# A change to a kernel

A Trainium2 kernel in raw Bass. Each change is traced through the code before it is run; then its result is given, and at the end why.

## The inputs

From the reference program:

~~~python
D_MODEL = 1024
BATCH = 1
SEQ = 1024
DEPTH = 1
CHUNK = 64
LEFT_CHUNKS = 8
BAND = LEFT_CHUNKS + 1
CONV_WIDTH = D_MODEL // 2
CONV_GROUP = 64
CONV_GROUPS = CONV_WIDTH // CONV_GROUP
CONV_K = 3
HEAD_DIM = 64
N_HEADS = (D_MODEL - CONV_WIDTH) // HEAD_DIM
ATTN_WIDTH = N_HEADS * HEAD_DIM
MIX_WIDTH = CONV_WIDTH + ATTN_WIDTH
IN_COLS = 3 * CONV_WIDTH + 3 * ATTN_WIDTH
REL_CLIP = 128
REL_TABLE = (CHUNK - 1) + REL_CLIP + 1
D_FF = 4 * D_MODEL
EPS = 1e-6
NEG_INF = -1e30
kernel_name = "hybrid_conv_chunkattn_block"
_drawn_inputs = setup_inputs
def setup_inputs(seed: int = 0) -> dict:
    key = jax.random.key(seed)
    ks = jax.random.split(key, 16)
    f32 = jnp.float32
    nrm = lambda k, shp, sc: jax.random.normal(k, shp, f32) * sc
    gain = lambda k, shp: 1.0 + 0.01 * jax.random.normal(k, shp, f32)
    return {
        "x": jax.random.normal(ks[0], (BATCH, SEQ, D_MODEL), f32),
        "norm_mix_g": gain(ks[1], (DEPTH, D_MODEL)),
        "w_in": nrm(ks[2], (DEPTH, D_MODEL, IN_COLS), D_MODEL ** -0.5),
        "conv_w": nrm(ks[3], (DEPTH, CONV_K, CONV_WIDTH), CONV_K ** -0.5),
        "conv_b": nrm(ks[4], (DEPTH, CONV_WIDTH), 0.01),
        "q_norm_g": gain(ks[5], (DEPTH, HEAD_DIM)),
        "k_norm_g": gain(ks[6], (DEPTH, HEAD_DIM)),
        "rel_bias": nrm(ks[7], (DEPTH, N_HEADS, REL_TABLE), 0.1),
        "conv_out_g": gain(ks[8], (DEPTH, CONV_WIDTH)),
        "attn_out_g": gain(ks[9], (DEPTH, ATTN_WIDTH)),
        "w_out": nrm(ks[10], (DEPTH, MIX_WIDTH, D_MODEL), MIX_WIDTH ** -0.5),
        "norm_mlp_g": gain(ks[11], (DEPTH, D_MODEL)),
        "w_mlp_in": nrm(ks[12], (DEPTH, D_MODEL, D_FF), D_MODEL ** -0.5),
        "w_mlp_out": nrm(ks[13], (DEPTH, D_FF, D_MODEL), D_FF ** -0.5),
    }
def setup_inputs(seed=0):
    import zlib
    import numpy as np
    out = dict(_drawn_inputs(seed))
    spreads = {}
    factors = {'norm_mix_g': 3.826,
     'conv_b': 64.0,
     'q_norm_g': 8.0,
     'k_norm_g': 8.0,
     'conv_out_g': 58.037,
     'attn_out_g': 56.689,
     'norm_mlp_g': 36.648,
     'rel_bias': 5.814}
    for name, (base, spread) in spreads.items():
        noise = np.random.default_rng([zlib.crc32(name.encode()), seed]).standard_normal(out[name].shape)
        drawn = base * np.exp(spread * noise) if base else spread * noise
        out[name] = __import__('jax').numpy.asarray(drawn.astype(out[name].dtype))
    for name, factor in factors.items():
        out[name] = (out[name] * factor).astype(out[name].dtype)
    return out
~~~

## The kernel

This version passes the check below. Parts that the changes do not touch are left out, as marked.

~~~python
import concourse.bass as bass
from concourse import mybir
from contextlib import ExitStack
F32 = mybir.dt.float32
F32R = mybir.dt.float32r
ALU = mybir.AluOpType
ACT = mybir.ActivationFunctionType
AX = mybir.AxisListType
P = 128
SEQ = 1024
DM = 1024
FF = 4 * DM
CHUNK = 64
LEFT = 8
CW = DM // 2
# ... lines 16 to 21 left out
NT = SEQ // P
KD = DM // P
HALF = 512
NH2 = SEQ // HALF
NPAIR = CW // P
PAIR = P // HD
MAXB = LEFT * CHUNK // P + 1
BANDW = MAXB * P
UNITS = NT * PAIR
# ... lines 31 to 35 left out
PASSES = ((0, 0), (0, 1), (1, 0))
HI, LO = 0, 1
CBASE = {"q": 3 * CW, "k": 4 * CW, "v": 5 * CW, "C": CW, "H": 2 * CW, "B": 0}
ORDER = ("q", "k", "v", "C", "H", "B")
NW = len(ORDER)
NSLOT = 3
def build(nc, x, norm_mix_g, w_in, conv_w, conv_b, q_norm_g, k_norm_g, rel_bias,
          conv_out_g, attn_out_g, w_out, norm_mlp_g, w_mlp_in, w_mlp_out, out):
    ctx = ExitStack()
    with ctx:
        BASE = 16512
        KB = 1024
        RA, RB, RC, RD, RE = (BASE + KB * o for o in (0, 64, 96, 128, 192))
        def plan(at):
            cur = [at]
# ... lines 51 to 58 left out
        actT = nc.alloc_sbuf_tensor_at("actT", [P, 2, KD, SEQ], F32R, offset=RA)
        xin = nc.alloc_sbuf_tensor_at("xin", [P, NT, DM], F32, offset=RB)
        ymix = nc.alloc_sbuf_tensor_at("ymix", [P, NT, KD, P], F32, offset=RB)
        put, top = plan(RB)
        w1 = put("w1", [P, 2, 2, KD, P], F32R)
# ... lines 64 to 78 left out
        wo = nc.alloc_sbuf_tensor_at("wo", [P, KD, 2, DM], F32R, offset=RD)
# ... lines 80 to 82 left out
        wsl = put("wsl", [P, NSLOT, 2, KD, P], F32R)
# ... lines 84 to 93 left out
        woraw = nc.alloc_sbuf_tensor_at("woraw", [P, 2 * KD, SEQ], F32, offset=RA)
# ... lines 95 to 98 left out
        raw = put("raw", [P, 2, KD * P], F32)
# ... lines 100 to 102 left out
        prm_all = put("prm_all", [P, 6, NPAIR], F32)
# ... lines 104 to 109 left out
        negm = put("negm", [P, UNITS], F32)
        esum = put("esum", [P, UNITS], F32)
# ... lines 112 to 116 left out
        def col(t):
            c = (t + NT // 2) % NT * P
            return slice(c, c + P)
        W0, W1_, W2_, CB, CG, AG = range(6)
        PJ = ctx.enter_context(nc.psum_tensor("PJ", [P, 2, HALF], F32))
        SC = ctx.enter_context(nc.psum_tensor("SC", [P, 2 * HALF], F32))
        PT = ctx.enter_context(nc.psum_tensor("PT", [P, 2 * HALF], F32))
        OB = ctx.enter_context(nc.psum_tensor("OB", [P, HALF], F32))
        SS = ctx.enter_context(nc.psum_tensor("SS", [P, HALF], F32))
        UP, UQ = OB[:, 0:2 * P].rearrange("p (b c) -> p b c", b=2), OB[:, 2 * P:4 * P]
        MM2BANK = [SC[:, 0:HALF], SC[:, HALF:2 * HALF], PT[:, 0:HALF], PT[:, HALF:2 * HALF], OB[:, :], SS[:, :]]
# ... lines 128 to 132 left out
        ssx_done sdx_done rsx_done xs_done tr_done xhi_done xlo_done junk_done
        whi_done w_ready proj_done ones_done vt_done sc_done pt_done pv_done us_done uq_done oq_done ot_done
# ... lines 135 to 137 left out
        wohi_done wo_ready ymhi_done ym_ready mix_done hadd_done
        mm1_done mm2_done relu_done hsq_done hhi_done hlo_done acc_done
        """.split()
        s = {n: ctx.enter_context(nc.semaphore(n)) for n in names}
        PRIMED = 3
# ... lines 143 to 147 left out
        wor_in = [ctx.enter_context(nc.semaphore(f"wor_in{i}")) for i in range(KD)]
# ... lines 149 to 154 left out
        N_B = NPAIR * NW
        RAW_B = N_B // 2
        G = 2 * NW
# ... lines 158 to 161 left out
        def _(sp):
            def load_in(it, w, more=0):
                cols = bass.ds(it * P + (CBASE[ORDER[w]] + more * P), P)
                sp.dma_start(raw_k[:, w % 2], w_in_t[:, :, cols]).then_inc(raw_in[w % 2], 16)
# ... lines 166 to 171 left out
            for i, g in enumerate((q_norm_g, k_norm_g)):
# ... lines 173 to 181 left out
            with sp.Fori(1, NPAIR) as nxt:
# ... lines 183 to 185 left out
            for w in range(2, NW):
                sp.wait_ge(s["w_ready"], (NPAIR - 1) * NW + w - 1)
                load_in(NPAIR - 1, w)
            sp.wait_ge(s["proj_done"], PRIMED + (NPAIR - 1) * G + 9)
            for k in range(KD):
# ... lines 191 to 218 left out
        def _(pool):
# ... lines 220 to 223 left out
            with pool.Fori(0, NPAIR) as it:
                for w in range(NW):
                    sl = w % NSLOT
                    pool.wait_ge(raw_in[w % 2], it * (NW // 2 * 16) + 16 * (w // 2 + 1))
                    wait_alone(pool, s["proj_done"], it * G + (PRIMED + (w + 1 if w >= NSLOT else w - 2)))
                    nc.gpsimd.tensor_copy(wsl[:, sl, HI], raw_k[:, w % 2]).then_inc(s["whi_done"], 1)
                    pool.wait_ge(s["whi_done"], it * NW + (w + 1))
                    nc.gpsimd.tensor_tensor(wsl[:, sl, LO], raw_k[:, w % 2], wsl[:, sl, HI].bitcast(F32),
                                            ALU.subtract).then_inc(s["w_ready"], 1)
            pool.wait_ge(s["tr_done"], NT + NT // 2)
            with pool.Fori(0, NFB) as b:
                for j, (kind, f) in enumerate(D_ORDER):
                    pool.wait_ge(raw_in[j % 2], b * (ND // 2 * 16) + 16 * (RAW_B + j // 2 + 1))
                    if kind == "w1":
                        wait_alone(pool, s["mm1_done"], b * (2 * FT) + (PRIMED + 2 * f - 2))
                        hi, lo, src = w1[:, f % 2, HI], w1[:, f % 2, LO], raw_k[:, j % 2]
                    else:
                        wait_alone(pool, s["mm2_done"], b * (2 * NT) + 1)
                        hi, lo, src = w2[:, HI, f], w2[:, LO, f], raw[:, j % 2, :]
                    nc.gpsimd.tensor_copy(hi, src).then_inc(s["whi_done"], 1)
                    pool.wait_ge(s["whi_done"], b * ND + (N_B + j + 1))
                    nc.gpsimd.tensor_tensor(lo, src, hi.bitcast(F32), ALU.subtract).then_inc(s["w_ready"], 1)
        GROUPS = (("q", 0), ("k", 0), ("v", 0), ("q", 1), ("k", 1), ("v", 1),
                  ("C", 0), ("H", 0), ("B", 0), ("C", 1), ("H", 1), ("B", 1))
        QKGROUP = (0, 1, 3, 4)
        TURN = (-1, 0, 2, 3, 4, 6)
        OTURN = (5, 9)
        LAST_OTURN = 7
# ... lines 252 to 258 stand in the diff
            return n % 2 if n < 4 else 2
        def keys(u):
            return min(u // 2 + 1, MAXB)
        def score_at(u):
            return P if keys(u) == MAXB else 0
        @block.scalar
        def _(act):
            act.sem_inc(s["ss_read"], 2)
            act.dma_start(rb[:, :], rel_bias[0]).then_inc(s["rel_in"], 16)
            act.wait_ge(s["masks_ok"], 3)
            act.activation(osd[:, 0:1], eps[:, 0:1], ACT.Sqrt).then_inc(s["act_warm"], 1)
            def x_stats(t):
                act.wait_ge(x_in[t], 16)
                if t:
                    act.wait_ge(s["ssx_done"], t)
                act.activation(junk[:, :], xin[:, t, :], ACT.Square, accum_out=ssx[:, t:t + 1]).then_inc(s["ssx_done"], 1)
# ... lines 275 to 277 left out
            def x_hi(t):
                act.wait_ge(s["tr_done"], t + 1)
                act.activation(actT[:, HI, :, t * P:(t + 1) * P],
                               (SC, PT)[t % 2][:, :].rearrange("p (k c) -> p k c", c=P), ACT.Copy).then_inc(s["xhi_done"], 1)
# ... lines 282 to 288 left out
            def take(it, n):
# ... lines 290 to 292 left out
                act.wait_ge(s["proj_done"], it * G + (PRIMED + g + 1))
                act.activation(zs[:, n % 2], PJ[:, g % 2], ACT.Copy).then_inc(s["zs_done"], 1)
                squares(it, n, PJ[:, g % 2])
            def deviation(it, n):
                act.wait_ge(s["ones_done"], it * 6 + (n + 1))
                act.activation(sq[:, zbuf(n)], SS[:, :], ACT.Sqrt, bias=eps[:, 0:1], scale=1.0 / HD).then_inc(s["ss_read"], 1)
            def qk_hi(it, n):
                act.wait_ge(s["zn_done"], it * 4 + (n + 1))
                act.activation((qT, kT)[n % 2][:, HI, half(n // 2)], zs[:, n % 2], ACT.Copy).then_inc(s["hi_done"], 1)
            def v_copy(it, n):
                g = 2 + 3 * n
                act.wait_ge(s["proj_done"], it * G + (PRIMED + g + 1))
                act.activation(vT[:, :], PJ[:, g % 2], ACT.Copy).then_inc(s["vcopy_done"], 1)
            def v_hi(it, n):
                act.wait_ge(s["vt_done"], it * 2 + (n + 1))
                act.activation(V[:, 4 * n:4 * n + 4, :, HI],
                               PT[:, HALF:SEQ].rearrange("p (t a d) -> p t a d", t=4, a=PAIR), ACT.Copy
                               ).then_inc(s["vhi_done"], 1)
            def c_copy(it, n):
                g = 6 + 3 * n
                act.wait_ge(s["proj_done"], it * G + (PRIMED + g + 1))
                if n:
                    act.wait_ge(s["u_done"], it * 2 + 1)
                act.activation(cs[:, :], PJ[:, g % 2], ACT.Copy).then_inc(s["cs_done"], 1)
            def exps(it, u):
                L = P * keys(u)
                act.wait_ge(s["sm_done"], it * UNITS + (u + 1))
                act.activation(prob[:, u % 2, 0:L], prob[:, u % 2, 0:L], ACT.Exp, bias=negm[:, u:u + 1], scale=-1.0,
                               accum_out=esum[:, u:u + 1]).then_inc(s["exp_done"], 1)
            def pt_hi(it, u):
                L = P * keys(u)
                act.wait_ge(s["pt_done"], it * UNITS + (u + 1))
                act.activation(pT[:, HI, 0:L], PT[:, 0:L], ACT.Copy).then_inc(s["pthi_done"], 1)
# ... lines 326 to 328 left out
            def o_store(it, g):
                act.wait_ge(s["ot_done"], it * 2 + (g + 1))
                act.activation(ymix[:, 4 * g:4 * g + 4, bass.ds(it + NPAIR, 1), :].rearrange("p t o c -> p t (o c)"),
                               SS[:, :].rearrange("p (t c) -> p t c", c=P), ACT.Copy,
# ... lines 333 to 343 left out
            def ym_hi(t):
                act.activation(actT[:, HI, :, col(t)], ymix[:, t], ACT.Copy).then_inc(s["ymhi_done"], 1)
            def wo_hi(k):
                act.wait_ge(wor_in[k], 16)
                act.activation(wo[:, k, HI, :].rearrange("p (a c) -> p a c", a=2), woraw[:, 2 * k:2 * k + 2, 0:HALF], ACT.Copy
                               ).then_inc(s["wohi_done"], 1)
            def iteration(it, last):
                exps(it, 0)
                for u in range(UNITS):
                    if u + 1 < UNITS:
# ... lines 354 to 357 left out
                    if u == 1:
                        deviation(it, 2)
# ... lines 360 to 362 left out
                        qk_hi(it, 2)
                        v_copy(it, 1)
                    if u == 4:
                        deviation(it, 3)
                        v_hi(it, 1)
                    if u == 5:
                        c_copy(it, 0)
                    if u == 6:
                        qk_hi(it, 3)
                    if u == 9:
                        act.wait_ge(s["y_done"], it * 2 + 1)
                        squares(it, 4, zs[:, 2])
                    if u == 10:
                        o_dev(it, 0)
                        c_copy(it, 1)
                    if u == 11:
# ... lines 379 to 391 stand in the diff
                    bias_load(it + 1)
                    qk_hi(it + 1, 0)
                    deviation(it + 1, 1)
                    o_dev(it, 1)
                    v_copy(it + 1, 0)
                    qk_hi(it + 1, 1)
# ... lines 398 to 409 stand in the diff
                    wo_hi(4)
                    o_store(it, 1)
                    act.wait_ge(s["znc_done"], 2 * NPAIR)
# ... lines 413 to 419 stand in the diff
            x_hi(NT - 2)
            x_hi(NT - 1)
            take(0, 1)
            deviation(0, 0)
            qk_hi(0, 0)
            deviation(0, 1)
            v_copy(0, 0)
            act.wait_ge(s["skew_out"], 16)
            bias_load(0)
            v_hi(0, 0)
            qk_hi(0, 1)
            with act.Fori(0, NPAIR - 1) as it:
                iteration(it, False)
            iteration(NPAIR - 1, True)
# ... lines 434 to 440 stand in the diff
                act.activation(ymix[:, t].rearrange("p k c -> p (k c)"), h[:, t, :], ACT.Square,
                               accum_out=ssx[:, t:t + 1]).then_inc(s["ssx_done"], 1)
                act.wait_ge(s["ssx_done"], NT + t + 1)
                act.activation(sdx[:, t:t + 1], ssx[:, t:t + 1], ACT.Sqrt, bias=eps[:, 0:1],
                               scale=1.0 / DM).then_inc(s["sdx_done"], 1)
                if t + 2 < NT:
                    ym_hi(t + 2)
                if t >= 1:
                    hn_hi(t - 1)
            hn_hi(NT - 1)
            with act.Fori(0, NFB) as b:
                def h_relu(g):
                    act.wait_ge(s["mm1_done"], b * (2 * FT) + (PRIMED + g + 1))
                    act.activation(relu[:, g % 2], PJ[:, g % 2], ACT.Relu).then_inc(s["relu_done"], 1)
                def h_hi(g):
                    act.wait_ge(s["hsq_done"], b * (2 * FT) + (g + 1))
                    act.activation(hid[:, HI, g // 2, half(1 - g % 2)], hsq[:, g % 2], ACT.Copy
# ... lines 458 to 462 left out
        def _(dve):
            vec = nc.vector
            vec.memset(eps[:, :], EPS).then_inc(s["masks_ok"], 1)
            vec.memset(bias[0:HD, :, BANDW - CHUNK:BANDW], NEG).then_inc(s["masks_ok"], 1)
            vec.memset(bias[HD:P, :, 0:CHUNK], NEG).then_inc(s["masks_ok"], 1)
            vec.memset(ones[:, :].bitcast(F32), 0.0).then_inc(s["mask_set"], 1)
            dve.wait_ge(s["mask_set"], 1)
            vec.memset(ones[0:HD, 0:HD].bitcast(F32), 1.0).then_inc(s["mask_set"], 1)
            vec.memset(ones[HD:P, HD:P].bitcast(F32), 1.0).then_inc(s["mask_set"], 1)
            flat = BANDW - CLIP
            dve.wait_ge(s["rel_in"], 16)
            vec.tensor_copy(rev[:, 0:flat], rb[:, NTAB - 1:NTAB].broadcast_to([NHEAD, flat])).then_inc(s["rev_built"], 1)
            vec.tensor_copy(rev[:, flat:flat + NTAB - 1], rb[:, NTAB - 2::-1]).then_inc(s["rev_built"], 1)
            vec.tensor_copy(rev[:, flat + NTAB - 1:REVW],
                            rb[:, 0:1].broadcast_to([NHEAD, REVW - flat - NTAB + 1])).then_inc(s["rev_built"], 1)
            def x_scale(t):
                dve.wait_ge(s["sdx_done"], t + 1)
                vec.reciprocal(rsx[:, t:t + 1], sdx[:, t:t + 1]).then_inc(s["rsx_done"], 1)
# ... lines 481 to 488 stand in the diff
                x_scale(t)
                if t >= 2:
                    dve.wait_ge(s["xhi_done"], t - 1)
                    lo_part(t - 2, slice((t - 2) * P, (t - 1) * P))
            def squares_lo(it, n):
                dve.wait_ge(s["sqh_done"], it * 6 + (n + 1))
                vec.tensor_tensor(sql[:, n % 2], sq[:, zbuf(n)], sqh[:, n % 2].bitcast(F32), ALU.subtract
                                  ).then_inc(s["sql_done"], 1)
            def inverse(it, n, part=None, extra=0):
                b = zbuf(n)
                c = slice(0, HALF) if part is None else slice(part * (HALF // 2), (part + 1) * (HALF // 2))
                if part != 1:
                    dve.wait_ge(s["ss_read"], it * 8 + (TURN[n] + 3 + extra))
                op = vec.reciprocal(sq[:, b, c], sq[:, b, c])
                if part != 0:
                    op.then_inc(s["rs_done" if n < 4 else "rsc_done"], 1)
# ... lines 505 to 508 left out
            def qk_lo(it, n):
                dst = (qT, kT)[n % 2]
                dve.wait_ge(s["hi_done"], it * 4 + (n + 1))
                vec.tensor_tensor(dst[:, LO, half(n // 2)], zs[:, n % 2], dst[:, HI, half(n // 2)].bitcast(F32),
                                  ALU.subtract).then_inc(s["qklo_done"], 1)
            def conv_gate(it, n):
                g = 7 + 3 * n
                dve.wait_ge(s["proj_done"], it * G + (PRIMED + g + 1))
                dve.wait_ge(s["cs_done"], it * 2 + (n + 1))
                dve.wait_ge(s["halo_done"], it * 2 + (n + 1))
                vec.tensor_tensor(ub[:, 2:HALF + 2], PJ[:, g % 2], cs[:, :], ALU.mult).then_inc(s["u_done"], 1)
            def conv_tap(it, n, i):
                z = zs[:, 2]
                if i == 0:
# ... lines 523 to 526 left out
                    vec.tensor_scalar(z, ub[:, 2:HALF + 2], prm[:, W2_:W2_ + 1], prm[:, CB:CB + 1], ALU.mult, ALU.add
                                      ).then_inc(s["t1_done"], 1)
                if i == 1:
                    dve.wait_ge(s["t1_done"], it * 2 + (n + 1))
                    vec.scalar_tensor_tensor(z, ub[:, 1:HALF + 1], prm[:, W1_:W1_ + 1], z, ALU.mult, ALU.add
                                             ).then_inc(s["t2_done"], 1)
                if i == 2:
                    dve.wait_ge(s["t2_done"], it * 2 + (n + 1))
                    vec.scalar_tensor_tensor(z, ub[:, 0:HALF], prm[:, W0:W0 + 1], z, ALU.mult, ALU.add
# ... lines 536 to 539 left out
            def conv_out(it, n):
                g = 8 + 3 * n
                dve.wait_ge(s["proj_done"], it * G + (PRIMED + g + 1))
                vec.tensor_tensor(zs[:, 2], PJ[:, g % 2], zs[:, 2], ALU.mult).then_inc(s["y_done"], 1)
            def conv_scale(it, n):
                dve.wait_ge(s["rsc_done"], it * 2 + (n + 1))
                vec.scalar_tensor_tensor(ymix[:, 4 * n:4 * n + 4, bass.ds(it, 1), :].rearrange("p t o c -> p t (o c)"),
                                         zs[:, 2].rearrange("p (t c) -> p t c", c=P), prm[:, CG:CG + 1],
                                         sq[:, 2].rearrange("p (t c) -> p t c", c=P), ALU.mult, ALU.mult
                                         ).then_inc(s["znc_done"], 1)
            def v_lo(it, n):
                dve.wait_ge(s["vhi_done"], it * 2 + (n + 1))
                t = slice(4 * n, 4 * n + 4)
                vec.tensor_tensor(V[:, t, :, LO], PT[:, HALF:SEQ].rearrange("p (t a d) -> p t a d", t=4, a=PAIR),
                                  V[:, t, :, HI].bitcast(F32), ALU.subtract).then_inc(s["vlo_done"], 1)
            def scores(it, u):
                L = P * keys(u)
                wait_alone(dve, s["sc_done"], it * UNITS + (u + 1))
                c0 = score_at(u)
                vec.tensor_tensor_reduce(out=prob[:, u % 2, 0:L], in0=SC[:, c0:c0 + L], in1=bias[:, u % 2, BANDW - L:BANDW],
                                         scale=-1.0, scalar=3.0e38, op0=ALU.add, op1=ALU.min,
                                         accum_out=negm[:, u:u + 1]).then_inc(s["sm_done"], 1)
            def pt_lo(it, u):
                L = P * keys(u)
                dve.wait_ge(s["pthi_done"], it * UNITS + (u + 1))
                vec.tensor_tensor(pT[:, LO, 0:L], PT[:, 0:L], pT[:, HI, 0:L].bitcast(F32), ALU.subtract
                                  ).then_inc(s["ptlo_done"], 1)
            def u_sum(it, u):
                dve.wait_ge(s["pv_done"], it * UNITS + (u + 1))
                if u >= 2:
                    dve.wait_ge(s["uq_done"], it * UNITS + (u - 1))
                vec.tensor_reduce(uT[:, u % 2], UP.rearrange("p b c -> p c b"), AX.X, ALU.add
                                  ).then_inc(s["us_done"], 1)
            og = on[:, :, :].rearrange("p g (u d) -> p g u d", d=HD)
            def o_sum(it, j):
                dve.wait_ge(s["uq_done"], it * UNITS + 2 * (j + 1))
                vec.tensor_reduce(og[:, j // 4, 2 * (j % 4):2 * (j % 4) + 2], UQ.rearrange("p (u a d) -> p u d a", u=2, a=2),
                                  AX.X, ALU.add).then_inc(s["oq_done"], 1)
            def per_unit(a):
                return a[:, :].rearrange("p (u o) -> p u o", o=1).broadcast_to([P, 8, HD])
            def o_scale(it, g):
                dve.wait_ge(s["exp_done"], it * UNITS + 8 * (g + 1))
                vec.reciprocal(orl[:, :], esum[:, 8 * g:8 * g + 8]).then_inc(s["rl_done"], 1)
                dve.wait_ge(s["rl_done"], it * 2 + (g + 1))
                dve.wait_ge(s["oq_done"], it * (UNITS // 2) + 4 * (g + 1))
                vec.tensor_tensor(og[:, g], og[:, g], per_unit(orl), ALU.mult).then_inc(s["osc_done"], 1)
                dve.wait_ge(s["osc_done"], it * 2 + (g + 1))
                vec.tensor_tensor(osq[:, :], on[:, g], on[:, g], ALU.mult).then_inc(s["osq_done"], 1)
                dve.wait_ge(s["osq_done"], it * 2 + (g + 1))
                vec.tensor_reduce(oss[:, :], osq[:, :].rearrange("p (u d) -> p u d", d=HD), AX.X, ALU.add
                                  ).then_inc(s["oss_done"], 1)
            def o_norm(it, g):
                dve.wait_ge(s["osd_done"], it * 2 + (g + 1))
                vec.reciprocal(ors[:, :], osd[:, :]).then_inc(s["ors_done"], 1)
                dve.wait_ge(s["ors_done"], it * 2 + (g + 1))
                vec.tensor_tensor(og[:, g], og[:, g], per_unit(ors), ALU.mult).then_inc(s["on_done"], 1)
            def ym_lo(t):
                dve.wait_ge(s["ymhi_done"], t + 1)
                vec.tensor_tensor(actT[:, LO, :, col(t)], ymix[:, t], actT[:, HI, :, col(t)].bitcast(F32), ALU.subtract
                                  ).then_inc(s["ym_ready"], 1)
            def wo_lo(k):
                dve.wait_ge(s["wohi_done"], k + 1)
                vec.tensor_tensor(wo[:, k, LO, :].rearrange("p (a c) -> p a c", a=2), woraw[:, 2 * k:2 * k + 2, 0:HALF],
# ... lines 603 to 609 stand in the diff
                    inverse(it, 2, 0)
                if at == "2a":
                    inverse(it, 2, 1)
                if at == "2b":
                    qk_scale(it, 2)
                    squares_lo(it, 3)
                if at == "3b":
                    qk_lo(it, 2)
                if at == "4b":
                    inverse(it, 3, 0)
                if at == "5a":
                    inverse(it, 3, 1)
                if at == "5b":
                    qk_scale(it, 3)
                    v_lo(it, 1)
                if at == "6b":
                    qk_lo(it, 3)
                if at == "7a":
                    conv_gate(it, 0)
                if at == "7b":
                    conv_tap(it, 0, 0)
                    conv_tap(it, 0, 1)
                if at == "8a":
                    conv_tap(it, 0, 2)
                if at == "9a":
                    conv_out(it, 0)
                if at == "9b":
                    o_scale(it, 0)
                if at == "10a":
                    squares_lo(it, 4)
                if at == "10b":
                    o_norm(it, 0)
                if at == "11b":
                    inverse(it, 4, 0)
                if at == "12a":
# ... lines 645 to 667 stand in the diff
                vec.memset(ub[:, 0:2], 0.0).then_inc(s["halo_done"], 1)
                dve.wait_ge(s["bias_in"], it * 64 + 64)
                scores(it, 0)
                for u in range(UNITS):
                    if u % 2 and u >= 3:
                        o_sum(it, (u - 3) // 2)
                    if u + 1 < UNITS:
                        scores(it, u + 1)
                    if u >= 1:
                        u_sum(it, u - 1)
                    extras(it, f"{u}a", last)
                    pt_lo(it, u)
                    extras(it, f"{u}b", last)
                if not last:
                    inverse(it + 1, 0, 0)
                    u_sum(it, UNITS - 1)
                    squares_lo(it + 1, 1)
                    inverse(it + 1, 0, 1)
                    qk_scale(it + 1, 0)
                    o_sum(it, UNITS // 2 - 1)
                    o_scale(it, 1)
                    inverse(it + 1, 1)
                    qk_scale(it + 1, 1)
                    qk_lo(it + 1, 0)
                    o_norm(it, 1)
                    qk_lo(it + 1, 1)
# ... lines 694 to 713 stand in the diff
                dve.wait_ge(s["xhi_done"], t + 1)
                lo_part(t, slice(t * P, (t + 1) * P))
# ... lines 716 to 723 stand in the diff
            qk_lo(0, 0)
            v_lo(0, 0)
            qk_lo(0, 1)
            with dve.Fori(0, NPAIR - 1) as it:
                iteration(it, False)
            iteration(NPAIR - 1, True)
            for t in range(NT):
                dve.wait_ge(xr_in[t], 16)
                for a in range(2):
                    if t == NT - 1 and a == 1:
# ... lines 734 to 740 stand in the diff
                    dve.wait_ge(s["g_again"], 16)
                dve.wait_ge(s["sdx_done"], NT + t + 1)
                vec.reciprocal(rsx[:, t:t + 1], sdx[:, t:t + 1]).then_inc(s["rsx_done"], 1)
                dve.wait_ge(s["rsx_done"], NT + t + 1)
                vec.scalar_tensor_tensor(ymix[:, t].rearrange("p k c -> p (k c)"), h[:, t, :], rsx[:, t:t + 1], gB[:, :],
# ... lines 746 to 754 stand in the diff
                    vec.scalar_tensor_tensor(hsq[:, g % 2], PJ[:, g % 2], 0.0, relu[:, g % 2], ALU.max, ALU.mult
                                             ).then_inc(s["hsq_done"], 1)
                def h_lo(g):
                    dve.wait_ge(s["hhi_done"], b * (2 * FT) + (g + 1))
                    c = half(1 - g % 2)
                    vec.tensor_tensor(hid[:, LO, g // 2, c], hsq[:, g % 2], hid[:, HI, g // 2, c].bitcast(F32),
                                      ALU.subtract).then_inc(s["hlo_done"], 1)
                for g in range(2 * FT):
                    h_square(g)
                    h_lo(g)
                for m in range(2 * NT):
                    t, a = m // 2, m % 2
                    dve.wait_ge(s["mm2_done"], b * (2 * NT) + (m + 2))
                    vec.tensor_tensor(h[:, t, half(a)], MM2BANK[2 * (t % 3) + a], h[:, t, half(a)], ALU.add
                                      ).then_inc(s["acc_done"], 1)
        @block.tensor
        def _(pe):
            mm = nc.tensor.matmul
            pe.sem_inc(s["proj_done"], PRIMED)
            pe.sem_inc(s["mm1_done"], PRIMED)
            pe.wait_ge(s["consts"], 2)
            def x_transpose(t):
# ... lines 777 to 779 left out
                bank = (SC, PT)[t % 2]
                for k in range(KD):
                    last = nc.tensor.transpose(bank[:, k * P:(k + 1) * P], xin[:, t, k * P:(k + 1) * P], ident[:, :])
                last.then_inc(s["tr_done"], 1)
            def group_product(it, g, r, first=False):
                kind, hf = GROUPS[g]
                w, k, (a, b) = ORDER.index(kind), r // 3, PASSES[r % 3]
                if r == 0:
                    if hf == 0:
# ... lines 789 to 798 left out
                last = mm(PJ[:, g % 2], wsl[:, w % NSLOT, a, k], actT[:, b, k, half(hf)],
                          start=(r == 0), stop=(r == 3 * KD - 1))
                if r == 3 * KD - 1:
                    last.then_inc(s["proj_done"], 1)
            def sum_squares(it, n, extra=0):
                pe.wait_ge(s["sql_done"], it * 6 + (n + 1))
                pe.wait_ge(s["ss_read"], it * 8 + (TURN[n] + 2 + extra))
                mm(SS[:, :], ones[:, :], sqh[:, n % 2], start=True, stop=False)
                mm(SS[:, :], ones[:, :], sql[:, n % 2], start=False, stop=True).then_inc(s["ones_done"], 1)
            def score(it, u):
# ... lines 809 to 813 left out
                if u:
                    pe.wait_ge(s["sm_done"], it * UNITS + u)
                at = score_at(u)
                k0 = (t - nb + 1) * P - at
                for c0, c1 in ((at, min(HALF, at + nb * P)), (HALF, at + nb * P)):
                    if c0 < c1:
                        for n, (a, b) in enumerate(PASSES):
                            last = mm(SC[:, c0:c1], qT[hp, a, t * P:(t + 1) * P], kT[hp, b, k0 + c0:k0 + c1],
                                      start=(n == 0), stop=(n == 2))
                last.then_inc(s["sc_done"], 1)
            def prob_transpose(it, u):
                pe.wait_ge(s["exp_done"], it * UNITS + (u + 1))
                if u == 8:
                    pe.wait_ge(s["vlo_done"], it * 2 + 2)
                if u:
                    pe.wait_ge(s["ptlo_done"], it * UNITS + u)
                for j in range(keys(u)):
                    last = nc.tensor.transpose(PT[:, j * P:(j + 1) * P], prob[:, u % 2, j * P:(j + 1) * P], ident[:, :])
                last.then_inc(s["pt_done"], 1)
            def prob_v(it, u):
                t, hh = u // 2, u % 2
                nb = keys(u)
                pe.wait_ge(s["ptlo_done"], it * UNITS + (u + 1))
                if u == 0:
                    pe.wait_ge(s["vlo_done"], it * 2 + 1)
                if u % 2 == 0 and u:
                    pe.wait_ge(s["oq_done"], it * (UNITS // 2) + u // 2)
                for j in range(nb):
                    last = mm(UP,
                              V[:, t - nb + 1 + j, hh].rearrange("p a d -> p (a d)"), pT[:, :, j * P:(j + 1) * P],
                              start=(j == 0), stop=(j == nb - 1))
                last.then_inc(s["pv_done"], 1)
            def u_transpose(it, u):
                pe.wait_ge(s["us_done"], it * UNITS + (u + 1))
                nc.tensor.transpose(UQ[:, u % 2 * P:(u % 2 + 1) * P], uT[:, u % 2], ident[:, :]).then_inc(s["uq_done"], 1)
            def o_transpose(it, g, turn):
                pe.wait_ge(s["on_done"], it * 2 + (g + 1))
                pe.wait_ge(s["ss_read"], it * 8 + (turn + 2))
# ... lines 852 to 857 stand in the diff
                    last = nc.tensor.transpose(PT[:, HALF + t * P:HALF + (t + 1) * P], vT[:, t * P:(t + 1) * P], ident[:, :])
                last.then_inc(s["vt_done"], 1)
            def iteration(it, last):
                n = 0
                def fill(count):
                    nonlocal n
                    for m in range(n, n + count):
                        g = NLEAD + m // (3 * KD)
                        group_product(it + g // G, g % G, m % (3 * KD))
                    n += count
                def extras(at):
                    if at == "1a":
                        sum_squares(it, 2)
                    if at == "4a":
                        sum_squares(it, 3)
                    if at == "4b":
                        v_transpose(it, 1)
                    if at == "10b":
# ... lines 876 to 885 stand in the diff
                    if u >= 2:
                        u_transpose(it, u - 2)
                    if u + 1 < UNITS:
                        score(it, u + 1)
                    fill(count // 2)
                    extras(f"{u}a")
                    if u >= 1:
                        prob_v(it, u - 1)
                    prob_transpose(it, u)
                    fill(count - count // 2)
                    extras(f"{u}b")
                if not last:
                    rest = REST + 4 * 3 * KD - n
                    fill(rest - 54)
                    u_transpose(it, UNITS - 2)
                    prob_v(it, UNITS - 1)
                    fill(6)
                    u_transpose(it, UNITS - 1)
                    fill(12)
                    sum_squares(it + 1, 1)
                    fill(18)
                    v_transpose(it + 1, 0)
                    fill(12)
                    o_transpose(it, 1, OTURN[1])
# ... lines 910 to 917 stand in the diff
            pe.wait_ge(s["xlo_done"], 4)
            for g in (0, 1):
                for r in range(3 * KD):
                    if r in (8, 16):
                        x_transpose(4 + 2 * g + r // 16)
                    group_product(0, g, r, first=True)
                if g:
                    sum_squares(0, 0, 1)
            for r in range(3 * KD):
                group_product(0, 2, r)
            sum_squares(0, 1, 1)
            pe.wait_ge(s["xlo_done"], NT)
            for r in range(3 * KD):
                group_product(0, 3, r)
                if r == 10:
                    v_transpose(0, 0)
# ... lines 934 to 968 stand in the diff
            with pe.Fori(0, NFB) as b:
                for g in range(2 * FT):
                    f = g // 2
                    if g % 2 == 0:
                        pe.wait_ge(s["w_ready"], b * ND + (N_B + D_ORDER.index(("w1", f)) + 1))
                    if g >= 2:
                        pe.wait_ge(s["hsq_done"], b * (2 * FT) + (g - 1))
                    for k in range(KD):
                        for n, (x0, x1) in enumerate(PASSES):
                            last = mm(PJ[:, g % 2], w1[:, f % 2, x0, k], actT[:, x1, k, half(1 - g % 2)],
                                      start=(k == 0 and n == 0), stop=(k == KD - 1 and n == 2))
                    last.then_inc(s["mm1_done"], 1)
                def mm2(t, a, f):
                    for n, (x0, x1) in enumerate(PASSES):
                        last = mm(MM2BANK[2 * (t % 3) + a], hid[:, x0, f, col(t)], w2[:, x1, f, half(a)],
                                  start=(f == 0 and n == 0), stop=(f == FT - 1 and n == 2))
                    if f == FT - 1:
                        last.then_inc(s["mm2_done"], 1)
# ... lines 987 to 1016 left out
~~~

## The check

Each version is built for the chip and then run in the instruction-level simulator with its race detector on. The run must end, and the outputs must be finite and agree with the reference within bounds. A version can fail by a data race, a semaphore race, a deadlock, NaN or inf, wrong values, a read of memory that it has not written, or a refusal by the build. The simulator fills memory that was never written with NaN and refuses most reads of bytes that still belong to an earlier tile. The race detector takes semaphore waits and drains, with what follows from them, as order. Queue order serves between TensorE's matmuls and transposes, except in the row-tile case below; on another engine it does not order a compute instruction's write after an earlier compute instruction's read, whatever the distance. It also counts as data races, when nothing orders them, two engines on one PSUM bank and 32-partition quadrant, reads included; two matmuls from different row tiles of one tiling mode into one bank and quadrant; and two Pool instructions in which different Q7 cores both read or both write the same 16 partitions, the cores being counted from each operand's start partition. A wait on an engine's compute instruction covers its earlier compute instructions. Most reads of SBUF or PSUM bytes last written under another tensor's name are refused, padding included.

## Change 1, to the kernel above

~~~diff
--- before.py
+++ after.py
@@ -252,7 +252,7 @@
         NLEAD = 4
         REST = (G - NLEAD) * 3 * KD
         FILL = (15,) * 12 + (12,) * 4
-        FILL_LAST = (13,) * 14 + (10, 0)
+        FILL_LAST = (14,) * 13 + (10, 0, 0)
         def half(n):
             return slice(n * HALF, (n + 1) * HALF)
         def zbuf(n):
@@ -379,13 +379,17 @@
                         deviation(it, 4)
                     if u == 12:
                         o_store(it, 0)
-                    if u == (14 if last else 13):
+                    if u == 13:
                         act.wait_ge(s["y_done"], it * 2 + 2)
                         squares(it, 5, zs[:, 2])
                     if u == 14 and not last:
                         take(it + 1, 0)
-                    if u == 15 and not last:
+                    if u == 15:
                         deviation(it, 5)
+                    if u == 14 and last:
+                        act.wait_ge(s["proj_done"], PRIMED + NPAIR * G)
+                        ym_hi(0)
+                        wo_hi(0)
                 if not last:
                     deviation(it + 1, 0)
                     take(it + 1, 1)
@@ -398,12 +402,9 @@
                     v_hi(it + 1, 0)
                     o_store(it, 1)
                 else:
-                    act.wait_ge(s["proj_done"], PRIMED + NPAIR * G)
-                    ym_hi(0)
-                    wo_hi(0)
+                    ym_hi(1)
                     wo_hi(1)
                     wo_hi(2)
-                    deviation(it, 5)
                     act.wait_ge(s["pv_done"], NPAIR * UNITS)
                     wo_hi(3)
                     o_dev(it, 1)
@@ -413,7 +414,6 @@
                     act.activation(osd[:, 0:1], eps[:, 0:1], ACT.Copy).then_inc(s["mix_done"], 1)
                     for k in range(5, KD):
                         wo_hi(k)
-                    ym_hi(1)
             act.wait_ge(s["rev_out"], 16)
             act.dma_start(skewd, bass.AP(revd.tensor, VARY, [[REVW, NHEAD], [0, P], [1, SKEW]])).then_inc(s["skew_out"], 16)
             take(0, 0)
@@ -434,7 +434,7 @@
             def hn_hi(t):
                 act.wait_ge(s["tr_done"], NT + t + 1)
                 act.activation(actT[:, HI, :, col(t)],
-                               (SC, PT)[t % 2][:, :].rearrange("p (k c) -> p k c", c=P), ACT.Copy).then_inc(s["xhi_done"], 1)
+                               (PT, SC)[t % 2][:, :].rearrange("p (k c) -> p k c", c=P), ACT.Copy).then_inc(s["xhi_done"], 1)
             for t in range(NT):
                 act.wait_ge(s["hadd_done"], 2 * t + 2)
                 act.wait_ge(s["ym_ready"], t + 1)
@@ -481,8 +481,8 @@
                 dve.wait_ge(s["rsx_done"], t + 1)
                 vec.scalar_tensor_tensor(xin[:, t, :], xin[:, t, :], rsx[:, t:t + 1], gB[:, :],
                                          ALU.mult, ALU.mult).then_inc(s["xs_done"], 1)
-            def lo_part(t, cols):
-                vec.tensor_tensor(actT[:, LO, :, cols], (SC, PT)[t % 2][:, :].rearrange("p (k c) -> p k c", c=P),
+            def lo_part(t, cols, banks=(SC, PT)):
+                vec.tensor_tensor(actT[:, LO, :, cols], banks[t % 2][:, :].rearrange("p (k c) -> p k c", c=P),
                                   actT[:, HI, :, cols].bitcast(F32), ALU.subtract).then_inc(s["xlo_done"], 1)
             dve.wait_ge(s["g_in"], 16)
             for t in range(NT):
@@ -603,7 +603,6 @@
                                   wo[:, k, HI, :].rearrange("p (a c) -> p a c", a=2).bitcast(F32), ALU.subtract
                                   ).then_inc(s["wo_ready"], 1)
             def extras(it, at, last):
-                gate1, tap1, tap23, out1, lo5 = ("12b", "13a", "13b", "14b", "15a") if last else ("11b", "12b", "13a", "13b", "14a")
                 if at == "0b":
                     squares_lo(it, 2)
                 if at == "1b":
@@ -645,23 +644,27 @@
                     inverse(it, 4, 1)
                 if at == "12b":
                     conv_scale(it, 0)
-                if at == gate1:
+                if at == "11b":
                     conv_gate(it, 1)
-                if at == tap1:
+                if at == "12b":
                     conv_tap(it, 1, 0)
-                if at == tap23:
+                if at == "13a":
                     conv_tap(it, 1, 1)
                     conv_tap(it, 1, 2)
-                if at == out1:
+                if at == "13b":
                     conv_out(it, 1)
-                if at == lo5:
+                if at == "14a":
                     squares_lo(it, 5)
-                if not last:
-                    if at == "15a":
+                if at == "14b" and last:
+                    ym_lo(0)
+                if at == "15a":
+                    if last:
+                        wo_lo(0)
+                    else:
                         squares_lo(it + 1, 0)
-                    if at == "15b":
-                        inverse(it, 5)
-                        conv_scale(it, 1)
+                if at == "15b":
+                    inverse(it, 5)
+                    conv_scale(it, 1)
             def iteration(it, last):
                 dve.wait_ge(s["ss_read"], it * 8 + 4)
                 vec.tensor_copy(prm[:, :], prm_all[:, :, bass.ds(it, 1)].rearrange("p a o -> p (a o)")).then_inc(s["prm_ready"], 1)
@@ -694,20 +697,15 @@
                     v_lo(it + 1, 0)
                 else:
                     u_sum(it, UNITS - 1)
-                    ym_lo(0)
-                    wo_lo(0)
+                    ym_lo(1)
                     wo_lo(1)
                     wo_lo(2)
                     o_sum(it, UNITS // 2 - 1)
                     o_scale(it, 1)
                     wo_lo(3)
                     o_norm(it, 1)
-                    wo_lo(4)
-                    inverse(it, 5)
-                    conv_scale(it, 1)
-                    for k in range(5, KD):
+                    for k in range(4, KD):
                         wo_lo(k)
-                    ym_lo(1)
             dve.wait_ge(s["masks_ok"], 3)
             squares_lo(0, 0)
             for t in (NT - 2, NT - 1):
@@ -716,8 +714,8 @@
             dve.wait_ge(s["prm_in"], 16 * 10)
             vec.tensor_scalar(gqk[:, 0:1], gqk[:, 0:1], HD ** -0.5, None, ALU.mult).then_inc(s["prm_g"], 1)
             dve.wait_ge(s["prm_g"], 1)
+            squares_lo(0, 1)
             inverse(0, 0, extra=1)
-            squares_lo(0, 1)
             qk_scale(0, 0)
             inverse(0, 1, extra=1)
             qk_scale(0, 1)
@@ -734,7 +732,7 @@
                         dve.wait_ge(s["mm2_done"], 1)
                     else:
                         dve.wait_ge(s["proj_done"], PRIMED + G * NPAIR + 2 * t + a + 1)
-                    vec.tensor_tensor(h[:, t, half(a)], PJ[:, a], h[:, t, half(a)], ALU.add).then_inc(s["hadd_done"], 1)
+                    vec.tensor_tensor(h[:, t, half(a)], SC[:, half(a)] if t == 1 else PJ[:, a], h[:, t, half(a)], ALU.add).then_inc(s["hadd_done"], 1)
                 if t + 2 < NT:
                     ym_lo(t + 2)
                 if t == 0:
@@ -746,9 +744,9 @@
                                          ALU.mult, ALU.mult).then_inc(s["xs_done"], 1)
                 if t >= 1:
                     dve.wait_ge(s["xhi_done"], NT + t)
-                    lo_part(t - 1, col(t - 1))
+                    lo_part(t - 1, col(t - 1), (PT, SC))
             dve.wait_ge(s["xhi_done"], 2 * NT)
-            lo_part(NT - 1, col(NT - 1))
+            lo_part(NT - 1, col(NT - 1), (PT, SC))
             with dve.Fori(0, NFB) as b:
                 def h_square(g):
                     dve.wait_ge(s["relu_done"], b * (2 * FT) + (g + 1))
@@ -852,6 +850,20 @@
                 for t in range(4):
                     last = nc.tensor.transpose(SS[:, t * P:(t + 1) * P], on[:, g, t * P:(t + 1) * P], ident[:, :])
                 last.then_inc(s["ot_done"], 1)
+            def w_out_products(t, hf, k):
+                for n, (a, b) in enumerate(PASSES):
+                    last = mm(SC[:, half(hf)] if t == 1 else PJ[:, hf], actT[:, a, k, col(t)], wo[:, k, b, half(hf)],
+                              start=(k == 0 and n == 0), stop=(k == KD - 1 and n == 2))
+                if k == KD - 1:
+                    last.then_inc(s["mm2_done" if t == NT - 1 and hf else "proj_done"], 1)
+            def w_out_both(k, tiles=(0, 1)):
+                for t in tiles:
+                    if k == 0:
+                        pe.wait_ge(s["ym_ready"], t + 1)
+                    if t == 0:
+                        pe.wait_ge(s["wo_ready"], k + 1)
+                    for hf in range(2):
+                        w_out_products(t, hf, k)
             def v_transpose(it, n):
                 pe.wait_ge(s["vcopy_done"], it * 2 + (n + 1))
                 for t in range(4):
@@ -876,10 +888,10 @@
                         sum_squares(it, 4)
                     if at == "11b":
                         o_transpose(it, 0, OTURN[0])
-                    if at == "14b" and not last:
+                    if at == "14b":
                         sum_squares(it, 5)
-                    if at == "15b":
-                        sum_squares(*((it, 5) if last else (it + 1, 0)))
+                    if at == "15b" and not last:
+                        sum_squares(it + 1, 0)
                 score(it, 0)
                 for u in range(UNITS):
                     count = (FILL_LAST if last else FILL)[u]
@@ -910,8 +922,16 @@
                     fill(6)
                 else:
                     assert n == REST
+                    w_out_both(0, (0,))
                     u_transpose(it, UNITS - 2)
                     prob_v(it, UNITS - 1)
+                    w_out_both(0, (1,))
+                    w_out_both(1)
+                    u_transpose(it, UNITS - 1)
+                    for k in range(2, KD):
+                        w_out_both(k)
+                        if k == 4:
+                            o_transpose(it, 1, LAST_OTURN)
             for t in range(4):
                 x_transpose(t)
             pe.wait_ge(s["mask_set"], 3)
@@ -934,35 +954,22 @@
             with pe.Fori(0, NPAIR - 1) as it:
                 iteration(it, False)
             iteration(NPAIR - 1, True)
-            def w_out_products(t, hf, k):
-                for n, (a, b) in enumerate(PASSES):
-                    last = mm(PJ[:, hf], actT[:, a, k, col(t)], wo[:, k, b, half(hf)],
-                              start=(k == 0 and n == 0), stop=(k == KD - 1 and n == 2))
-                if k == KD - 1:
-                    last.then_inc(s["mm2_done" if t == NT - 1 and hf else "proj_done"], 1)
             def h_transpose(t):
                 pe.wait_ge(s["xs_done"], NT + t + 1)
                 if t >= 2:
                     pe.wait_ge(s["xlo_done"], NT + t - 1)
-                bank = (SC, PT)[t % 2]
+                bank = (PT, SC)[t % 2]
                 for k in range(KD):
                     last = nc.tensor.transpose(bank[:, k * P:(k + 1) * P], ymix[:, t, k, :], ident[:, :])
                 last.then_inc(s["tr_done"], 1)
-            pe.wait_ge(s["ym_ready"], 1)
-            for k in range(KD):
-                pe.wait_ge(s["wo_ready"], k + 1)
-                for hf in range(2):
-                    w_out_products(0, hf, k)
-                if k == 0:
-                    u_transpose(NPAIR - 1, UNITS - 1)
-                if k == 3:
-                    o_transpose(NPAIR - 1, 1, LAST_OTURN)
-            for t in range(1, NT):
+            for t in range(2, NT):
                 pe.wait_ge(s["ym_ready"], t + 1)
                 for hf in range(2):
-                    pe.wait_ge(s["hadd_done"], 2 * t - 1 + hf)
+                    pe.wait_ge(s["hadd_done"], 2 * t - 1 + hf if t > 2 else 1 + hf)
                     for k in range(KD):
                         w_out_products(t, hf, k)
+                if t == 2:
+                    h_transpose(0)
                 h_transpose(t - 1)
             h_transpose(NT - 1)
             pe.wait_ge(s["xlo_done"], 2 * NT)
~~~

### Trace

**1. Hunks in order.**
- `FILL_LAST`: (14)×13, 10, 0, 0. This spreads the last iteration's projection matmuls on PJ.
- ACT `iteration`: `squares(it, 5)` moves to u=13 and `deviation(it, 5)` to u=15 for both forms. `ym_hi(0)` and `wo_hi(0)` move to u=14 of the last form, and `ym_hi(1)` moves right after its loop.
- `hn_hi` and `lo_part`: banks swap to (PT, SC).
- DVE `extras`: one schedule for conv half 1, with `ym_lo(0)` at 14b, `wo_lo(0)` at 15a, and `inverse(5)`/`conv_scale(1)` at 15b. The tail is reordered.
- DVE prologue: `squares_lo(0, 1)` goes before `inverse(0, 0)`.
- DVE residual add: t=1 reads SC.
- PE: `w_out_products` moves up. `w_out_both` interleaves tiles 0 (PJ) and 1 (SC), `sum_squares(5)` sits at 14b, and the later loop starts at t=2.

**2. Fill counts.** 14·13+10 = 192 and REST = 8·24 = 192, so `assert n == REST` holds. Group g ends at n = 24(g−3). Group 9 (C1) ends at 144, in the first half of u=10 (140+7). Group 10 (H1) ends at 168, at the end of u=11. Group 11 (B1) ends at 192, at the end of u=13. Does any consumer wait too early? `c_copy(it, 1)` is at ACT u=10. `conv_gate(it, 1)` is at DVE 11b, after `pt_lo(11)`, and `prob_transpose(11)` precedes the second half of the fill, so PE can reach 168. `conv_out(it, 1)` at 13b likewise waits only for PE's second fill of u=13. Group 10 starts in u=10 on PJ 0, last read by `conv_out(it, 0)` at 9a. Group 11 starts in u=12 on PJ 1, last read by `c_copy` at u=10. No cycle appears. The r==0 waits are left out.

**3. SS turns.** `sum_squares(it, 5)` waits `ss_read` at it·8+8, the turn after `o_transpose(it, 0)` (turn 5), whose reader is `o_store(it, 0)` at ACT u=12. PE stands at 14b, DVE `squares_lo(5)` at 14a, and ACT `squares(5)` at u=13 behind `y_done` it·2+2. `deviation(5)` at u=15 waits `ones_done` it·6+6 and raises the ninth value. `inverse(5)` wants TURN 6+3 = 9, and `o_transpose(…, LAST_OTURN)` wants 7+2 = 9. These values agree. `sq[:, 2]` is rewritten by `squares(5)` only after `y_done`, which covers the `conv_scale(it, 0)` read at 12b.

**4. `ym_hi(0)` at u=14: are its inputs complete and its outputs free?** It reads `ymix[:, 0]`, whose conv columns come from `conv_scale(·, 0)`. The `y_done` wait at ACT u=13 is met by DVE 13b, after 12b, so those are covered. The attention columns come from ACT's own `o_store(it, 0)` at u=12, and queue order alone would not serve. However, 13b follows `pt_lo(13)`, which waits `pthi_done`. `pt_hi(13)` must stand before the `y_done` wait, since otherwise the non-last form would never finish, and it stands after u=12's `o_store`. The chain returns to ACT and orders the write before the read. Its output is `actT` columns 512–639; `proj_done` ≥ PRIMED+NPAIR·G covers all projection reads. `woraw[..., 0:HALF]` uses only columns 0–511 of the same 64 KiB.

**5. `wo_hi(0)` at u=14.** `wo[:, 0]` is 8 KiB at RD. `wsl` takes 24 KiB, equal to `wo` slices 0–2, and the `proj_done` wait frees it, while slice 3 still waits `pv_done`. Lines 80–82 are left out, so `wsl` starting exactly at RD is not visible; the printed waits fit it. `wor_in[0]` comes from a DMA issued after group 8 ends, so it does not depend on the tail.

**6. DVE and PE in the tail: a cycle?**
- DVE 14b `ym_lo(0)` waits ACT u=14, whose added `proj_done` wait needs only PE u=13. 15a `wo_lo(0)` waits `wohi_done` 1.
- PE then runs `w_out_both(0, (0,))` with `ym_ready` 1 and `wo_ready` 1, then `u_transpose(14)` and `prob_v(15)`.
- DVE `u_sum(15)` waits `pv_done`, then does `ym_lo(1)`, `wo_lo(1)`, `wo_lo(2)`. PE k=0 tile 1 takes `ym_ready` 2 and k=1 takes `wo_ready` 2, then `u_transpose(15)`.
- `o_sum(7)` and `o_scale(1)` follow, then `wo_lo(3)`. ACT does `wo_hi(3)` (after `pv_done`), `o_dev(1)`, `wo_hi(4)`. DVE does `o_norm(1)` and `wo_lo(4)`. PE k=4 has `wo_ready` 5, then `o_transpose`.
- ACT `o_store(1)` precedes `wo_hi(5)`, and PE needs `wo_ready` 6 only at k=5, after `o_transpose`.

Every wait points backward, so this ends.

**7. Does the earlier final `znc_done` weaken `mix_done`?** The old final `conv_scale` came after `o_norm`; now it is at 15b. `o_store(1)` waits `ot_done`, PE waited `on_done`, and `on_done` covers DVE through `o_norm(1)`. So the ACT write of `osd[:, 0:1]` and `mix_done` still follow those reads. `wo_lo(4)` does not drop out either: PE waited `wo_ready` 5 at k=4, before `o_transpose`. The SP users of `mix_done` are left out.

**8. PSUM for tile 1.** Before PE writes SC it has waited `ptlo_done` of unit 15, after DVE `scores(15)`, the last SC reader. PJ 0 and 1 were last read at 11b and 13b, and `ym_ready` 1 (14b) covers both. The four open groups sit in four separate banks, so no `start` clears another's bits; the Trainium skill's PSUM page gives the zero region as one 2 KiB bank over the written quadrants.

**9. Residual loop.** At k=7 `proj_done` rises in order t0h0, t0h1, t1h0, t1h1, matching `2 * t + a + 1`. Tile 2 waits `hadd_done` 1 and 2, the two PJ reads of tile 0. Tile 3 waits 5 and 6, tile 2's reads; the loop continues likewise to 13 and 14 at t=7. `h_transpose(0)` writes PT, last read by `pt_lo(15)`. `h_transpose(1)` writes SC after `xs_done` NT+2, which follows both DVE adds from SC. `h_transpose(2)` returns to PT behind `xlo_done` NT+1. ACT, DVE and PE all name (PT, SC)[t%2].

**10. Does delaying `h_transpose(0)` past tile 2 block anything?** ACT t=1 stalls in `hn_hi(0)` after `ym_hi(3)`. Tile 2 needs `ym_ready` 3, from DVE t=0, after ACT's `ym_hi(2)`. DVE t=1 publishes `xs_done` before its `xhi_done` wait. Tile 3 needs `hadd_done` 5, from DVE t=2 after `lo_part(0)`, which `h_transpose(0)` has released. It runs. `mm2` into SC/PT follows `xlo_done` 2·NT.

**11. Prologue swap.** `squares_lo(0, 1)` waits `sqh_done` 2 from `take(0, 1)`, which ACT issues before `deviation(0, 0)` and which needs group 1 and `x_hi(7)`. Those depend on `lo_part` calls earlier on DVE, not on `inverse(0, 0)`. Buffers differ (`sq` 1 against 0).

**12. Weighing.** No printed line yields a race, cycle or wrong count. The riskiest new access is `ym_hi(0)` reading `ymix` inside the loop, closed by `act.wait_ge(s["y_done"], it * 2 + 2)` through `pthi_done`. The residual risk is the hidden layout around `wsl` and the SP lines. The forecast is a pass.

Verdict before the run: it passes the check (chance of passing: 86 in 100).

### Result

The version passed the check.

## Why change 1 passed

A near version deadlocked:

~~~text
DeadlockException: Deadlock detected!
simulate(): machine quiescent with 37 timeline(s) still parked — deadlock:
  core 0 I-1828: parked on SemWait { wait: SyncWait { sync_type: semaphore, id: 170, ant_name: Some("wohi_done"), wait_mode: sem_ge_imm, wait_value: Some(6), wait_reg: None }, receive_overhead_ns: 7 }
  core 0 I-202: parked on SemWait { wait: SyncWait { sync_type: semaphore, id: 174, ant_name: Some("mix_done"), wait_mode: sem_ge_imm, wait_value: Some(1), wait_reg: None }, receive_overhead_ns: 0 }
[cut]
~~~

From that version to this one:

~~~diff
--- before.py
+++ after.py
@@ -931,5 +931,5 @@
                     for k in range(2, KD):
                         w_out_both(k)
-                        if k == 5:
+                        if k == 4:
                             o_transpose(it, 1, LAST_OTURN)
             for t in range(4):
~~~

The place where the two versions differ is the last iteration's tail, where `o_transpose(it, 1, LAST_OTURN)` sits among the output-projection products. ACT's printed order there is `wo_hi(4)`, `o_store(it, 1)`, the wait on `znc_done`, `mix_done`, and only then `wo_hi(k)` for k from 5. `o_store` waits `ot_done`, which `o_transpose` raises. So PE must issue that transpose before it first waits for slice 5.

`if k == 4:` does this. Up to k=4 PE needs `wo_ready` 5, which `wo_lo(4)` gives after `wo_hi(4)`, and neither depends on the transpose. `o_norm(it, 1)` precedes `wo_lo(4)` on DVE, so the transpose's `on_done` is also met.

With `if k == 5:` PE first waits `wo_ready` 6 in `w_out_both(5)`. That needs `wo_lo(5)`, which waits `wohi_done` 6. `wo_hi(5)` stands behind `o_store`, and `o_store` behind the transpose: a cycle. The message shows a wait on `wohi_done` for 6, likely DVE's `wo_lo(5)`, and a wait on `mix_done` for 1, which ACT raises only after `o_store`. The other parked timelines are cut.

The deciding rule comes from the code: each queue meets its waits in the printed order.

The trace in hindsight. Step 6 decided it: it placed `o_transpose` after k=4 and noted that "PE needs `wo_ready` 6 only at k=5, after `o_transpose`", exactly the order the near version reversed. Step 12 ranked the `ymix` read as riskiest; the near run shows that moving the transpose one slice later deadlocks. Step 4 inferred the place of `pt_hi(13)` from left-out lines, step 5 left the start of `wsl` open, and step 7 left the users of `mix_done` open. The pass settles these for the simulator's check only; the chip is not run.

To carry over. When work is interleaved into a product loop that waits slice by slice, list the other engine's queue order and check that the interleaved step is issued before the first slice wait whose producer stands behind that step's consumer.
